# A change to a kernel

A Trainium2 kernel in Tile for eight cores. Each change is traced through the code before it is run; then its result is given, and at the end why.

## The inputs

From the reference program:

~~~python
D_MODEL = 1024
BATCH = 1
SEQ = 512
DEPTH = 2
N_MIXERS = 2
N_A_LAYERS = (DEPTH + 1) // 2
N_B_LAYERS = DEPTH // 2
SSM_GROUP = 16
SSM_GROUPS = D_MODEL // SSM_GROUP
SSM_STATE = 64
N_DIR = 2
DT_MIN = 1e-3
DT_MAX = 1e-1
CONV_WIDTH = 3
MEM_LEN = 256
XATTN_HEADS = 4
XATTN_HEAD_DIM = D_MODEL // XATTN_HEADS
D_FF = 4 * D_MODEL
EPS = 1e-6
kernel_name = "hybrid_s5_shortconv_encoder"
~~~

The reference program's inputs, by name, type and shape, before any split over the cores:

~~~text
x: bfloat16 [1, 512, 1024]
mem: bfloat16 [1, 256, 1024]
norm_mix: bfloat16 [2, 1024]
norm_xattn: bfloat16 [2, 1024]
norm_mem: bfloat16 [2, 1024]
norm_ffn: bfloat16 [2, 1024]
norm_final: bfloat16 [1024]
a_w_in: bfloat16 [1, 1024, 1024]
a_lambda_re: bfloat16 [1, 2, 64, 64]
a_lambda_im: bfloat16 [1, 2, 64, 64]
a_log_dt: bfloat16 [1, 2, 64]
a_b_re: bfloat16 [1, 2, 64, 64, 16]
a_b_im: bfloat16 [1, 2, 64, 64, 16]
a_c_re: bfloat16 [1, 2, 64, 16, 64]
a_c_im: bfloat16 [1, 2, 64, 16, 64]
a_d: bfloat16 [1, 64, 16]
a_w_glu: bfloat16 [1, 1024, 1024]
a_w_out: bfloat16 [1, 1024, 1024]
b_w_in: bfloat16 [1, 1024, 3072]
b_conv_w: bfloat16 [1, 3, 1024]
b_w_out: bfloat16 [1, 1024, 1024]
x_w_q: bfloat16 [2, 1024, 1024]
x_w_kv: bfloat16 [2, 1024, 2048]
x_w_o: bfloat16 [2, 1024, 1024]
f_w1: bfloat16 [2, 1024, 4096]
f_w2: bfloat16 [2, 4096, 1024]
~~~

## The kernel

This version passes the check below. Parts that the changes do not touch are left out, as marked.

~~~python
import math
from concourse import mybir
from concourse import masks
F32, BF16, F16 = mybir.dt.float32, mybir.dt.bfloat16, mybir.dt.float16
AF = mybir.ActivationFunctionType
OP = mybir.AluOpType
AX = mybir.AxisListType
ALL = ("core_a", "core_b", "hbm")
GROUPS = [list(range(8))]
EPS = 1e-6
MAGIC = 12582912.0
TWO_PI = 6.283185
HALF = 256
def input_shard_spec():
    col = (None, None, ALL)
    ssm = (None, None, ALL, None)
    ssm5 = (None, None, ALL, None, None)
    return {
        "x": col, "a_w_in": col, "a_w_glu": col, "a_w_out": col, "b_w_out": col,
        "x_w_o": col, "f_w1": col, "f_w2": (None, ALL, None),
        "x_w_q": (None, None, ("core_a", "core_b")),
        "a_lambda_re": ssm, "a_lambda_im": ssm, "a_log_dt": col,
# ... lines 23 to 27 left out
def kernel(tc, ins, outs):
# ... lines 29 to 34 left out
    with ExitStack() as st:
        cst = st.enter_context(tc.sbuf_pool(name="cst", bufs=1))
        wp = st.enter_context(tc.sbuf_pool(name="wp", bufs=1))
        wk = st.enter_context(tc.sbuf_pool(name="wk", bufs=2))
# ... lines 39 to 41 left out
        s5 = s5_scope.__enter__()
        def mm(shape=None, dt=F32):
            return pp.tile(shape or [128, 512], dt, name="mm", tag="mm", bufs=4)
        def mk(shape=None, dt=F32):
            return pp.tile(shape or [128, 512], dt, name="mk", tag="mk", bufs=1)
        def tr(shape, dt):
            return pp.tile(shape, dt, name="tr", tag="tr", bufs=2)
        def sm(shape, dt=F32):
            return pp.tile(shape, dt, name="sm", tag="sm", bufs=1)
        dma = nc.sync.dma_start
        V, S, G, T = nc.vector, nc.scalar, nc.gpsimd, nc.tensor
        gate = []
        def later(inst):
            for g in gate:
                tc.add_manual_dep(inst.ins, g.ins.name, mybir.DependencyInfo(
                    mybir.DependencyClass.Sync, mybir.DependencyReason.DATA), reason="load behind the exchange")
        def wload(name, src, n, parts=1, which=None, t=None):
            t = t or wp.tile([128, src.shape[0] // 128, n], BF16, name=name)
            v = src.rearrange("(k p) n -> p k n", p=128)
            kk = src.shape[0] // 128 // parts
            for i in which or range(parts):
                later(dma(out=t[:, i * kk:(i + 1) * kk], in_=v[:, i * kk:(i + 1) * kk]))
            return t
        PRE = S.preload_act_table_set
        PRE("natural_log_exp_and_others")
        xs = s5.tile([128, 4, 128], BF16, name="xs")
        gt = cst.tile([128, 128], BF16, name="gt")
        gt2 = cst.tile([128, 128], BF16, name="gt2")
        ldt = cst.tile([128, 2], BF16, name="ldt")
        V.memset(gt[:], 0.0)
        V.memset(gt2[:], 0.0)
        S.dma_start(out=xs[:], in_=ins["x"][0].rearrange("(b p) f -> p b f", p=128))
# ... lines 74 to 79 left out
        br = s5.tile([128, 8, 16], BF16, name="br")
        bi = s5.tile([128, 8, 16], BF16, name="bi")
        cr0 = s5.tile([128, 2, 64], BF16, name="cr0")
        ci0 = s5.tile([128, 2, 64], BF16, name="ci0")
# ... lines 84 to 88 left out
        db = s5.tile([128, 8, 16], BF16, name="db")
# ... lines 90 to 95 left out
        mem = cst.tile([128, 2, 1024], BF16, name="mem")
        w_k, w_v, w_q, w_o, w_1, w_2 = [], [], [], [], [], []
        def load_kv(i):
            w_k.append(wload(f"w_k{i}", ins["x_w_kv"][i][:, bass.ds(head * 256, 256)], 256))
            w_v.append(wload(f"w_v{i}", ins["x_w_kv"][i][:, bass.ds(head * 256 + 1024, 256)], 256))
        def load_layer(i):
            load_qo(i)
            load_1(i)
            load_2(i)
        def load_qo(i):
            w_q.append(wload(f"w_q{i}", ins["x_w_q"][i], 256))
            w_o.append(wload(f"w_o{i}", ins["x_w_o"][i], 128))
        def load_1(i):
            w_1.append(wload(f"w_1{i}", ins["f_w1"][i], 512, 2))
        def load_2(i):
            w_2.append(wload(f"w_2{i}", ins["f_w2"][i], 1024, 2))
        def warm(n):
            ps = mk()
            for _ in range(n):
                T.matmul(ps[:], idh[:], Zf[:, 0:512], start=True, stop=True)
        ET = mybir.EngineType
        order = tc.manual_schedule(engines={ET.PE, ET.Activation, ET.DVE})
        order.__enter__()
        idf = cst.tile([128, 128], F32, name="idf")
        masks.make_identity(nc, idf[:])
        idb = cst.tile([128, 128], BF16, name="idb")
        V.tensor_copy(idb[:], idf[:])
        idh = cst.tile([128, 128], F16, name="idh")
        V.tensor_copy(idh[:], idf[:])
        oneb = cst.tile([128, 1], BF16, name="oneb")
        V.memset(oneb[:], 1.0)
        epst = cst.tile([128, 1], F32, name="epst")
        V.memset(epst[:], EPS)
        halfpi = cst.tile([128, 1], F32, name="halfpi")
        V.memset(halfpi[:], math.pi / 2)
        ln16 = cst.tile([128, 1], F32, name="ln16")
        V.memset(ln16[:], -math.log(16.0))
        E = s5.tile([128, 18], F32, name="E")
# ... lines 134 to 139 left out
        K64 = s5.tile([128, 64], F32, name="K64")
        G.iota(K64[:], [[1, 64]], base=0, **io)
        Z = s5.tile([128, 8, 240], F16, name="Z")
        V.memset(Z[:], 0.0)
        SH = s5.tile([128, 352], F16, name="SH")
        G.memset(SH[:], 0.0)
        V.tensor_copy(SH[:, 112:240], idh[:])
        Zf = cst.tile([128, 512], F16, name="Zf")
        G.memset(Zf[:], 1.0)
        V.tensor_copy(Z[:, :, 112:128], idh[:].rearrange("p (g h) -> p g h", g=8))
        sent = []
        def allgather(stream, src, dst, pattern):
            with tc.collective(replica_groups=GROUPS, shared_outs=[dst], sems=1, stream=stream) as cc:
                (recv,) = cc.sems
                inc = cc.remote_dma_broadcast_einops(dst, src, remote_sem=recv, repeat=pattern)
                sent.append(cc.last_trigger)
                cc.wait_inc(recv, inc, acquire=[dst])
        def alltoall(stream, src, dst, pattern):
            with tc.collective(replica_groups=GROUPS, shared_outs=[dst], sems=1, stream=stream) as cc:
                (recv,) = cc.sems
                inc = cc.remote_dma_broadcast_einops(dst, src, remote_sem=recv, rearrange=pattern)
                sent.append(cc.last_trigger)
                cc.wait_inc(recv, inc, acquire=[dst])
        def norm_part(half, h, g, tag=""):
            w = h.shape[-1]
            pay = ex.tile([128, w // 2 + w // 128], F32, name=f"pay{half}{tag}", tag=f"pay{half}{tag}", bufs=1 if tag else None)
            sq = wk.tile([128, HALF], BF16, name="sq", tag="sq")
            S.activation(sq[:, 0:w], h, AF.Square)
            V.tensor_scalar(pay[:, 0:w // 2].bitcast(F16), h, g, None, op0=OP.mult)
            return pay, sq, w, tag
        def norm_send(half, part):
            pay, sq, w, tag = part
            nb = w // 128
            ps = sm([128, nb])
            for b in range(nb):
                T.matmul(ps[:, b:b + 1], sq[:, b * 128:(b + 1) * 128], oneb[:], start=True, stop=True)
            (S.copy if tag else V.tensor_copy)(pay[:, w // 2:], ps[:])
            ev = (e2 if tag else ex).tile([128, 8, w // 2 + nb], F32, name=f"ev{half}{tag}", tag=f"ev{half}{tag}", bufs=1)
            allgather(f"s{2 if tag == 'b' else half}", pay[:], ev[:], "R p f -> S p R f")
            return ev
        def send_norm(half, h, g):
            return norm_send(half, norm_part(half, h, g))
        def stats(ssv, nb, *powers, bias=0.0):
            t = wk.tile([128, nb], F32, name="sst", tag="sst", bufs=4)
            V.tensor_reduce(t[:], ssv.rearrange("p r b -> p b r"), axis=AX.X, op=OP.add)
            S.activation(t[:], t[:], AF.Ln, scale=1.0 / 1024, bias=epst[:])
            rs = []
            for power in powers:
                r = wk.tile([128, nb], F32, name="rst", tag="rst", bufs=6)
                S.activation(r[:], t[:], AF.Exp, scale=power, bias=bias)
                rs.append(r)
            return rs if len(rs) > 1 else rs[0]
        def rows(r, nb, name, ps=None):
            ps = tr([128, nb, 128], F32) if ps is None else ps
            for b in range(nb):
                T.transpose(ps[:, b, :], r[:, b:b + 1].to_broadcast([128, 128]), idf[:])
            t = wk.tile([128, HALF], F32, name=name, tag=name)[:, 0:nb * 128]
            S.activation(t, ps[:].rearrange("p b t -> p (b t)"), AF.Copy)
            return t
        def gathered(ps, w, rhs, n=8, col=slice(0, 128)):
            for k in range(n):
                T.matmul(ps, w[:, k, col], rhs(k), start=(k == 0), stop=(k == n - 1))
        def gains(src, name, alloc=None):
            gps = (alloc or tr)([128, 128], BF16)
            T.transpose(gps[:], src[:], idb[:])
            t = cst.tile([128, 128], F32, name=name)
            V.tensor_copy(t[:], gps[:])
            return t
        xps = tr([128, 4, 128], BF16)
        for b in range(4):
            T.transpose(xps[:, b, :], xs[:, b, :], idb[:])
        V.tensor_copy(gt[64:72, :].rearrange("g (r p) -> g r p", r=2), ldt[64:72, :].unsqueeze(2).to_broadcast([8, 2, 64]))
        gc0 = gains(gt, "gc0")
        h = [cst.tile([128, HALF], F32, name=f"h{c}") for c in range(2)]
        g_mix = [gc0[:, 32:33], gc0[:, 33:34]]
        evx = []
        xsq = wk.tile([128, 128], BF16, name="xsq", tag="xsq")
        for c in range(2):
            pay = ex.tile([128, HALF // 2 + 2], F32, name=f"pay{c}", tag=f"pay{c}")
            for b in range(2):
                S.activation(xsq[:], xs[:, 2 * c + b, :], AF.Square, accum_out=pay[:, HALF // 2 + b:HALF // 2 + b + 1])
            evx.append(pay)
        for c in range(2):
            pay = evx[c]
            S.activation(pay[:, 0:HALF // 2].bitcast(F16), xps[:, 2 * c:2 * c + 2, :].rearrange("p b t -> p (b t)"), AF.Copy, scale=g_mix[0])
            ev = ex.tile([128, 8, HALF // 2 + 2], F32, name=f"ev{c}", tag=f"ev{c}", bufs=1)
            allgather(f"s{c}", pay[:], ev[:], "R p f -> S p R f")
            evx[c] = ev
        gate[:] = sent[-2:]
        later(dma(out=mem[:], in_=ins["mem"][0].rearrange("(b p) f -> p b f", p=128)))
        load_kv(0)
        w_glu = wload("w_glu", ins["a_w_glu"][0], 128)
# ... lines 232 to 234 left out
        b_in = wp.tile([128, 3, 8, 128], BF16, name="b_in")
        b_out = None
        def b_in_load(s_):
            later(dma(out=b_in[:, s_], in_=ins["b_w_in"][0][:, bass.ds(pid * 128 + s_ * 1024, 128)].rearrange("(k p) n -> p k n", p=128)))
        lre, lim = gc0[:, 0:8], gc0[:, 8:16]
        sc = lambda n, w: s5.tile([128, 8, w], F32, name=n)
        s8 = lambda n: s5.tile([128, 8], F32, name=n)
        dt = s5.tile([128, 8], F32, name="dt")
# ... lines 243 to 250 left out
        alp = s5.tile([128, 8], F32, name="alp")
        tau = s5.tile([128, 8], F32, name="tau")
# ... lines 253 to 256 left out
        ang = s5.tile([128, 8, 18], F32, name="ang")
        rnd = s5.tile([128, 8, 18], F32, name="rnd")
        V.tensor_tensor(ang[:], Eb, tau[:].unsqueeze(2).to_broadcast([128, 8, 18]), op=OP.mult)
        V.tensor_tensor(mag[:], Eb, alp[:].unsqueeze(2).to_broadcast([128, 8, 18]), op=OP.mult)
        V.tensor_scalar(rnd[:], ang[:], MAGIC, MAGIC, op0=OP.add, op1=OP.subtract)
        V.tensor_tensor(ang[:], ang[:], rnd[:], op=OP.subtract)
        S.activation(mag[:], mag[:], AF.Exp)
        cps = tr([128, 2, 128], BF16)
        T.transpose(cps[:, 0, :], cr0[:].rearrange("q r p -> q (r p)"), idb[:])
        T.transpose(cps[:, 1, :], ci0[:].rearrange("q r p -> q (r p)"), idb[:])
        Cre = s5.tile([128, 8, 16], F16, name="Cre")
        nCim = s5.tile([128, 8, 16], F16, name="nCim")
        PRE("trig_and_small")
        sinp, cosp = sc("sinp", 18), sc("cosp", 18)
        S.activation(sinp[:], ang[:], AF.Sin, scale=TWO_PI)
        aang = s5.tile([128, 8, 18], F32, name="aang")
        S.activation(aang[:], ang[:], AF.Abs)
        S.activation(cosp[:], aang[:], AF.Sin, scale=-TWO_PI, bias=halfpi[:])
        rot = s5.tile([128, 8, 64], F32, name="rot")
        rrd = s5.tile([128, 8, 64], F32, name="rrd")
        V.tensor_tensor(rot[:], K64[:].unsqueeze(1).to_broadcast([128, 8, 64]), ang[:, :, 17:18].to_broadcast([128, 8, 64]), op=OP.mult)
        V.tensor_scalar(rrd[:], rot[:], MAGIC, MAGIC, op0=OP.add, op1=OP.subtract)
        V.tensor_tensor(rot[:], rot[:], rrd[:], op=OP.subtract)
        sinr = s5.tile([128, 8, 64], F16, name="sinr")
        cosr = s5.tile([128, 8, 64], F16, name="cosr")
        S.activation(sinr[:], rot[:], AF.Sin, scale=TWO_PI)
        arot = rrd
        S.activation(arot[:], rot[:], AF.Abs)
        S.activation(cosr[:], arot[:], AF.Sin, scale=-TWO_PI, bias=halfpi[:])
        PRE("natural_log_exp_and_others")
        CZ = s5.tile([128, 2, 2, 8, 16], F16, name="CZ")
        G.memset(CZ[:], 0.0)
        S.activation(Cre[:], cps[:, 0, :].rearrange("q (g h) -> q g h", g=8), AF.Copy)
        S.activation(nCim[:], cps[:, 1, :].rearrange("q (g h) -> q g h", g=8), AF.Copy, scale=-1.0)
        are, aim = [s5.tile([128, 8, 16], F16, name=n) for n in ("are", "aim")]
        ar1, ai1 = s5.tile([128, 8], F32, name="ar1"), s5.tile([128, 8], F32, name="ai1")
        V.tensor_tensor(ai1[:], mag[:, :, 16], sinp[:, :, 16], op=OP.mult)
        V.tensor_tensor(aim[:], mag[:, :, 0:16], sinp[:, :, 0:16], op=OP.mult)
        V.tensor_tensor(ar1[:], mag[:, :, 16], cosp[:, :, 16], op=OP.mult)
        V.tensor_tensor(are[:], mag[:, :, 0:16], cosp[:, :, 0:16], op=OP.mult)
        a1i = ai1[:]
        V.tensor_scalar(am1[:], ar1[:], -1.0, None, op0=OP.add)
# ... lines 299 to 307 left out
        def cmul(eng, o_re, o_im, xr, xi, yr, yi, shape, tag, neg=False, mid=None):
            t = []
            for n in range(2):
                big = s5.tile([128, 2, 6 if len(shape) == 4 else 8] + shape[2:], F16, name=f"{tag}{n}", tag=f"{tag}{n}", bufs=1)[:, :, 0:shape[1]]
                t += [big[:, 0], big[:, 1]]
            eng.tensor_tensor(t[0], xr, yr, op=OP.mult)
            eng.tensor_tensor(t[1], xi, yi, op=OP.mult)
            eng.tensor_tensor(o_re, t[0], t[1], op=OP.add if neg else OP.subtract)
            if mid:
                mid()
            eng.tensor_tensor(t[2], xr, yi, op=OP.mult)
            eng.tensor_tensor(t[3], xi, yr, op=OP.mult)
            return eng.tensor_tensor(o_im, t[2], t[3], op=OP.subtract if neg else OP.add)
        Bre = s5.tile([128, 8, 16], F16, name="Bre")
        Bim = s5.tile([128, 8, 16], F16, name="Bim")
        q3 = lambda t: t[:].unsqueeze(2).to_broadcast([128, 8, 16])
        rs = [stats(evx[c][:, :, HALF // 2:], 2, -0.5) for c in range(2)]
        cmul(V, Bre[:], Bim[:], q3(qre), q3(qim), br[:], bi[:], [128, 8, 16], "rq")
        dec = s5.tile([128, 8, 64], F32, name="dec")
        G.tensor_copy(dec[:], mag[:, :, 17:18].to_broadcast([128, 8, 64]))
        G.memset(dec[:, :, 0:1], 0.0)
        psu = []
        for c in range(2):
            ps = mm()
            gathered(ps[:, 0:HALF], w_in, lambda k: evx[c][:, k, 0:HALF // 2].bitcast(F16))
            psu.append(ps)
        rx = [rows(rs[c], 2, "rb") for c in range(2)]
        mss = cst.tile([128, 2], F32, name="mss")
        msq = wk.tile([128, 1024], BF16, name="msq", tag="mh", bufs=1)
        def mem_sq(b):
            S.activation(msq[:], mem[:, b, :], AF.Square, accum_out=mss[:, b:b + 1])
        usb = s5.tile([128, 8, 64], F16, name="usb")
        def put_u():
            for c in range(2):
                V.tensor_tensor(usb[:, :, c * 32:(c + 1) * 32].rearrange("p j k -> p k j"),
                                psu[c][:, 0:HALF].rearrange("p (k j) -> p k j", j=8),
                                rx[c][:].rearrange("p (k j) -> p k j", j=8), op=OP.mult)
        sh4 = [128, 8, 8, 16]
        pw = lambda t, o, gs: t[:, :, o:o + 8].unsqueeze(3).to_broadcast(sh4)[:, gs]
        vec = lambda t, gs: t[:].unsqueeze(2).to_broadcast(sh4)[:, gs]
        WTre = s5.tile(sh4, F16, name="WTre")
        WTim = s5.tile(sh4, F16, name="WTim")
        Cr = s5.tile(sh4, F16, name="Cr")
        nCi = s5.tile(sh4, F16, name="nCi")
        def cpart(gs):
            cmul(G, Cr[:, gs], nCi[:, gs], pw(are, 8, gs), pw(aim, 8, gs), vec(Cre, gs), vec(nCim, gs),
                 [128, gs.stop - gs.start, 8, 16], "pt", neg=True)
        for eng, tag, gs in ((G, "pt", slice(6, 8)), (V, "rv", slice(0, 6))):
            last = cmul(eng, WTre[:, gs], WTim[:, gs], pw(are, 0, gs), pw(aim, 0, gs), vec(Bre, gs), vec(Bim, gs),
                 [128, gs.stop - gs.start, 8, 16], tag, mid=put_u if eng is V else None)
            if eng is G:
                last_g = last
        dg = s5.tile([128, 8, 16], BF16, name="dg")
        with tc.issue_after(last_g.ins):
            G.tensor_tensor(dg[:], db[:], idf[:, 112:128].unsqueeze(1).to_broadcast([128, 8, 16]), op=OP.mult)
            for n, t in enumerate((Cre, nCim)):
                G.tensor_copy(CZ[0:64, 0, n], t[0:64])
                G.tensor_copy(CZ[64:128, 1, n], t[64:128])
        cpart(slice(0, 4))
        cpart(slice(4, 8))
        Win = []
        def win(t):
            o = s5.tile([128, 8, 128], F16, name=f"Win{len(Win)}")
            ps = mm([128, 8, 128], F16)
            for g in range(8):
                T.transpose(ps[:, g, :], t[:, g].rearrange("p j h -> p (j h)"), idh[:])
            S.activation(o[:], ps[:], AF.Copy)
            Win.append(o)
        win(WTre)
        psU = mm([128, 8, 64])
        for g in range(8):
            for j in range(8):
                T.matmul(psU[:, g, :], Z[:, g, (7 - j) * 16:(7 - j) * 16 + 128], usb[:, j, :], start=(j == 0), stop=(j == 7))
        U = s5.tile([128, 8, 64], F16, name="U")
        V.tensor_copy(U[:], psU[:])
        mem_sq(0)
        mem_sq(1)
        rm = cst.tile([128, 2], F32, name="rm")
        S.activation(rm[:], mss[:], AF.Ln, scale=1.0 / 1024, bias=epst[:])
        S.activation(rm[:], rm[:], AF.Exp, scale=-0.5)
        win(WTim)
        gc = gains(gt2, "gc", mk)
        memT = cst.tile([128, 8, 256], BF16, name="memT")
        memps = []
        for k2, al in enumerate((mk, mm)):
            ps = al([128, 4, 256], BF16)
            for k in range(4):
                for b in range(2):
                    T.transpose(ps[:, k, b * 128:(b + 1) * 128], mem[:, b, (k2 * 4 + k) * 128:(k2 * 4 + k + 1) * 128], idb[:])
            memps.append(ps)
        def mem_evac(k2):
            V.tensor_copy(memT[:, k2 * 4:(k2 + 1) * 4, :], memps[k2][:])
        mem_evac(0)
        mem_evac(1)
        w16 = []
        for n in range(2):
            ps = mm([128, 8, 64])
            for g in range(8):
                T.matmul(ps[0:64, g, 1:64], Win[n][:, g, 0:64], U[:, g, 0:63], start=True, stop=True)
                T.matmul(ps[64:128, g, 1:64], Win[n][:, g, 64:128], U[:, g, 63:0:-1], start=True, stop=True)
            o = s5.tile([128, 8, 64], F16, name=f"w16{n}")
            G.memset(o[:, :, 0:1], 0.0)
            (V.tensor_copy if n else S.copy)(o[:, :, 1:64], ps[:, :, 1:64])
            w16.append(o)
        psF = mm([128, 2, 8, 16])
        T.matmul(psF[:, 0], idb[:], dg[:], start=True, stop=False)
        for r in range(2):
            for g in range(8):
# ... lines 416 to 419 left out
        Fs = s5.tile([128, 2, 8, 16], F16, name="Fs")
        S.activation(Fs[:], psF[:], AF.Copy)
        s3 = [128, 8, 64]
        ta = lambda n, dt_=F16: s5.tile(s3, dt_, name=n, tag=n, bufs=1)
# ... lines 424 to 434 left out
        V.tensor_tensor_scan(f2(hr), f2(dec), f2(wr), 0.0, op0=OP.mult, op1=OP.add)
        V.tensor_tensor_scan(f2(hi_), f2(dec), f2(wi), 0.0, op0=OP.mult, op1=OP.add)
        sr, si = ta("sr"), ta("si")
        q1, q2, q3_, q4 = ta("p1"), ta("p2"), ta("p3"), ta("p4")
        for gs in (slice(0, 4), slice(4, 8)):
# ... lines 440 to 450 left out
        mh = ml = None
        def gained(i, ks, low=False):
            for k in ks:
                S.activation(mh[:, k, :], memT[:, k, :], AF.Copy, scale=g_mem[i][:, k:k + 1])
                if low:
                    lows(i, (k,))
        def lows(i, ks):
            for k in ks:
                V.scalar_tensor_tensor(ml[:, k, :], memT[:, k, :], g_mem[i][:, k:k + 1], mh[:, k, :], op0=OP.mult, op1=OP.subtract)
        def new_gained():
            nonlocal mh, ml
            mh = wk.tile([128, 8, 256], F16, name="mh", tag="mh", bufs=1)
            ml = wk.tile([128, 8, 256], F16, name="ml", tag="ml", bufs=1)
        kv = [tuple(cst.tile([128, 2, 256], F16, name=f"{n}{i}") for n in ("kh", "kl", "vv")) for i in range(2)]
        kps, vps = {}, {}
        def k_mm(i, d, low):
            if not low:
                kps[d] = (mk if d == 0 else tr)([128, 256], F32)
            for k in range(8):
                T.matmul(kps[d][:], w_k[i][:, k, d * 128:(d + 1) * 128], (ml if low else mh)[:, k, :],
                         start=(k == 0 and not low), stop=(k == 7 and low))
        def k_out(i, d):
            kh, kl, vv = kv[i]
            kf = wk.tile([128, 256], F32, name="kf", tag="kf")
            V.tensor_tensor(kf[:], kps[d][:], rmb[:], op=OP.mult)
            S.activation(kh[:, d, :], kf[:], AF.Copy)
            G.tensor_tensor(kl[:, d, :], kf[:], kh[:, d, :], op=OP.subtract)
        def v_mm(i, b, ks=range(8)):
            if ks[0] == 0:
                vps[b] = (mm if i == 0 else mk)([128, 256])
            for k in ks:
                T.matmul(vps[b][:], mh[:, k, b * 128:(b + 1) * 128], w_v[i][:, k, :], start=(k == 0), stop=(k == 7))
        def v_out(i, b):
            S.activation(kv[i][2][:, b, :], vps[b][:], AF.Copy, scale=rm[:, b:b + 1])
        new_gained()
        gained(0, range(3))
        M = s5.tile([128, 8, 128], F16, name="M")
        for j4 in range(2):
            ps = mm([128, 4, 8, 16])
            for jj in range(4):
                j = j4 * 4 + jj
                T.matmul(ps[:, jj], SH[:, 112 + (7 - j) * 16:240 + (7 - j) * 16], Fs[:, 0], start=True, stop=False)
                T.matmul(ps[:, jj], SH[:, 112 - j * 16:240 - j * 16], Fs[:, 1], start=False, stop=True)
            S.activation(M[:].rearrange("p g (j h) -> p j g h", j=8)[:, j4 * 4:(j4 + 1) * 4], ps[:], AF.Copy)
        gained(0, range(3, 8))
        rmb = rows(rm, 2, "rmb")
        k_mm(0, 0, False)
        k_mm(0, 1, False)
        zT = s5.tile([64, 8, 8, 16], F16, name="zT")
# ... lines 500 to 512 left out
        for c in range(2):
            t = cst.tile([128, HALF], F16, name=f"z{c}")
            V.tensor_copy(t[:].rearrange("p (k j) -> p j k", j=8), zps[:, :, c * 32:(c + 1) * 32])
            z.append(t)
            e = ex.tile([128, 8, HALF], F16, name=f"eg{c}", tag=f"eg{c}")
            allgather(f"s{c}", t[:], e[:], "R p f -> S p R f")
            evz.append(e)
        v_mm(0, 0)
        v_mm(0, 1)
        lows(0, range(4, 8))
        k_mm(0, 0, True)
        v_out(0, 0)
        v_out(0, 1)
        dgf = cst.tile([128, 128], BF16, name="dgf")
        S.activation(dgf[:], idf[:], AF.Copy, scale=g_fin)
        hf = [cst.tile([128, HALF], F16, name=f"hf{c}") for c in range(2)]
        dgw = cst.tile([128, 3, 128], BF16, name="dgw")
# ... lines 530 to 534 left out
        for c in range(2):
            ps = mm()
            gathered(ps[:, 0:HALF], w_glu, lambda k: evz[c][:, k, :])
            th = wk.tile([128, HALF], F16, name="th", tag="th")
            S.activation(th[:], ps[:, 0:HALF], AF.Tanh, scale=0.5)
            z2 = ex.tile([128, HALF], F16, name=f"z2{c}", tag=f"pl{c}")
            V.scalar_tensor_tensor(z2[:], th[:], 1.0, z[c][:], op0=OP.add, op1=OP.mult)
            e = ex.tile([128, 8, HALF], F16, name=f"eg{c}", tag=f"eg{c}")
            allgather(f"s{c}", z2[:], e[:], "R p f -> S p R f")
            evg.append(e)
        PRE("natural_log_exp_and_others")
        k_mm(0, 1, True)
        k_out(0, 0)
        k_out(0, 1)
        new_gained()
        gained(1, range(3))
        s5_scope.__exit__(None, None, None)
        wp = st.enter_context(tc.sbuf_pool(name="wp1", bufs=1, reuse_waits="tile"))
        e2 = st.enter_context(tc.sbuf_pool(name="e2", bufs=1, reuse_waits="tile"))
        def xattn_send(i, c, fill=None):
            sq = wk.tile([128, HALF], BF16, name="sq", tag="sq")
            S.activation(sq[:], h[c][:], AF.Square)
            fill() if fill else warm(3)
            ps = sm([128, 2])
            for b in range(2):
                T.matmul(ps[:, b:b + 1], sq[:, b * 128:(b + 1) * 128], oneb[:], start=True, stop=True)
            pay = e2.tile([128, 2, 128], F16, name=f"qp{c}", tag=f"qp{c}")
            V.tensor_scalar(pay[:], h[c][:].rearrange("p (e t) -> p e t", e=2), g_xat[i], None, op0=OP.mult)
            rep = e2.tile([128, 4, 2, 65], F32, name=f"qr{c}", tag=f"qr{c}", bufs=1)
            V.tensor_copy(rep[:, :, :, 0:64], pay[:].bitcast(F32).unsqueeze(1).to_broadcast([128, 4, 2, 64]))
            V.tensor_copy(rep[:, :, :, 64:65], ps[:].unsqueeze(1).unsqueeze(3).to_broadcast([128, 4, 2, 1]))
            ev = e2.tile([128, 8, 65], F32, name=f"qe{c}", tag=f"qe{c}", bufs=1)
            alltoall(f"s{c}", rep[:].rearrange("p a e t -> p (a e) t"), ev[:], "R p S f -> S p R f")
            return ev
        gate[:] = sent[-2:-1]
        b_in_load(0)
        qe = []
        for c in range(2):
            ps = mm()
            gathered(ps[:, 0:HALF], w_out, lambda k: evg[c][:, k, :])
            V.scalar_tensor_tensor(h[c][:], ps[:, 0:HALF], 0.5, h[c][:], op0=OP.mult, op1=OP.add)
            qe.append(xattn_send(0, c))
            if c == 0:
                gained(1, range(3, 6))
        gained(1, range(6, 8))
        gate[:] = sent[-1:]
        b_in_load(1)
        def b_out_load():
            nonlocal b_out
            b_out = wload("b_out", ins["b_w_out"][0], 128)
        def attention(i, qe, kv):
            kh, kl, vv = kv
            p_, out_ = [], []
            def start(c):
                return stats(qe[c][:, :, 64:65], 1, -0.5, bias=ln16[:])
            def query(c):
                ps = mm([128, 2, 128])
                for d in range(2):
                    for k in range(8):
                        T.matmul(ps[:, d, :], w_q[i][:, k, d * 128:(d + 1) * 128], qe[c][:, k, 0:64].bitcast(F16), start=(k == 0), stop=(k == 7))
                return ps
            def split(ps):
                qh = wk.tile([128, 2, 128], F16, name="qh", tag="qh")
                ql = wk.tile([128, 2, 128], F16, name="ql", tag="ql")
                S.activation(qh[:], ps[:], AF.Copy)
                V.tensor_tensor(ql[:], ps[:], qh[:], op=OP.subtract)
                return qh, ql
            def scores(q):
                qh, ql = q
                ps = mm()
                n = 0
                for a_, b_ in ((qh, kh), (ql, kh), (qh, kl)):
                    for d in range(2):
                        T.matmul(ps[:, 0:256], a_[:, d, :], b_[:, d, :], start=(n == 0), stop=(n == 5))
                        n += 1
                return ps
            def weights(ps, r16):
                mx = wk.tile([128, 1], F32, name="mx", tag="mx")
                V.reduce_max(mx[:], ps[:, 0:256], axis=AX.X)
                nm = wk.tile([128, 1], F32, name="nm", tag="nm")
                V.scalar_tensor_tensor(nm[:], mx[:], -1.0, r16[:], op0=OP.mult, op1=OP.mult)
                pe = wk.tile([128, 256], F16, name="pe", tag="pe")
                sm_ = wk.tile([128, 1], F32, name="smx", tag="smx")
                S.activation(pe[:], ps[:, 0:256], AF.Exp, scale=r16[:], bias=nm[:], accum_out=sm_[:])
                V.reciprocal(sm_[:], sm_[:])
                pn = wk.tile([128, 256], F16, name="pn", tag="pn")
                V.tensor_scalar(pn[:], pe[:], sm_[:], None, op0=OP.mult)
                return pn
            def turned(pn):
                pt = tr([128, 2, 128], F16)
                for b in range(2):
                    T.transpose(pt[:, b, :], pn[:, b * 128:(b + 1) * 128], idh[:])
                pts = wk.tile([128, 2, 128], F16, name="pts", tag="pts")
                V.tensor_copy(pts[:], pt[:])
                return pts
            def send_o(c, pts):
                ps = mm([128, 2, 128])
                for d in range(2):
                    for b in range(2):
                        T.matmul(ps[:, d, :], vv[:, b, d * 128:(d + 1) * 128], pts[:, b, :], start=(b == 0), stop=(b == 1))
                o = ex.tile([128, 2, 128], F16, name=f"o{c}", tag=f"pl{c}")
                S.activation(o[:], ps[:], AF.Copy)
                e = ex.tile([128, 8, 2, 128], F16, name=f"eg{c}", tag=f"eg{c}")
                allgather(f"s{c}", o[:].rearrange("p d t -> p (d t)"), e[:].rearrange("p r d t -> p r (d t)"), "R p f -> S p R f")
                out_.append(e)
# ... lines 640 to 658 left out
        def xattn_out(i, c, e):
            ps = mm([128, 2, 128])
            for k in range(8):
                T.matmul(ps[:], w_o[i][:, k, :], e[:, (k // 2) * 2:(k // 2) * 2 + 2, k % 2, :], start=(k == 0), stop=(k == 7))
            V.tensor_tensor(h[c][:], ps[:].rearrange("p e t -> p (e t)"), h[c][:], op=OP.add)
        def up(i, c, ev, a, ms):
            for m in ms:
                ps = mm()
                gathered(ps[:, 0:HALF], w_1[i], lambda k: ev[:, k, 0:HALF // 2].bitcast(F16), col=slice(m * 128, (m + 1) * 128))
                rl = wk.tile([128, HALF], F16, name="rl", tag="rl")
                S.activation(rl[:], ps[:, 0:HALF], AF.Relu)
                V.tensor_tensor(a[:, m, :], rl[:], rl[:], op=OP.mult)
        def down(i, c, a, mid={}, lo=0, hi=HALF, tag=""):
            w = hi - lo
            n = 512 // w
            part = e2.tile([128, 8, w], BF16, name=f"pt{c}{tag}", tag=f"pt{c}{tag}", bufs=1)
# ... lines 675 to 690 left out
            rv = e2.tile([128, 8, w], BF16, name=f"rv{c}{tag}", tag=f"rv{c}{tag}", bufs=1)
            alltoall(f"s{c + (lo > 0)}", part[:], rv[:], "R p S f -> S p R f")
            return rv
        def mlp_sum(rv, w=HALF):
            ps = mm()
            for r in range(8):
                T.matmul(ps[:, 0:w], idb[:], rv[:, r, :], start=(r == 0), stop=(r == 7))
            return ps
        def mlp_add(c, ps, r2, lo=0, hi=HALF, dst=None):
            w = hi - lo
            t = wk.tile([128, HALF], F32, name="mt", tag="mt")
            V.tensor_tensor(t[:, 0:w], ps[:, 0:w], r2[:, lo:hi], op=OP.mult)
            V.tensor_tensor(h[c][:, lo:hi] if dst is None else dst, t[:, 0:w], h[c][:, lo:hi], op=OP.add)
        def mlp_out(c, rv, r2, lo=0, hi=HALF, dst=None):
            mlp_add(c, mlp_sum(rv, hi - lo), r2, lo, hi, dst)
        def attn_ffn(i, qe):
            oe = attention(i, qe, kv[i])
            if i == 0:
                lows(1, range(4))
            ev = []
            xattn_out(i, 0, oe[0])
            part = norm_part(0, h[0][:], g_ffn[i])
            if i == 0:
                v_mm(1, 1)
            else:
                warm(3)
            ev.append(norm_send(0, part))
            if i == 0:
                v_out(1, 1)
            xattn_out(i, 1, oe[1])
            part = norm_part(1, h[1][:], g_ffn[i])
            if i == 0:
                k_mm(1, 0, False)
            else:
                warm(3)
            ev.append(norm_send(1, part))
            if i == 0:
                gate[:] = sent[-1:]
                b_out_load()
                load_qo(1)
                w_1.append(wload("w_11", ins["f_w1"][1], 512, 2, (0,)))
                lows(1, range(4, 8))
            else:
                warm(1)
            a = [e2.tile([128, 4, HALF], BF16, name="a", tag="a", bufs=2) for c in range(2)]
            st0 = stats(ev[0][:, :, HALF // 2:], 2, -1.0)
            up(i, 0, ev[0], a[0], range(4))
            st1 = stats(ev[1][:, :, HALF // 2:], 2, -1.0)
            up(i, 1, ev[1], a[1], range(1))
            rv0 = down(i, 0, a[0])
            if i == 0:
                gate[:] = sent[-1:]
                wload("w_11", ins["f_w1"][1], 512, 2, (1,), w_1[1])
            r20 = rows(st0, 2, "rb")
            up(i, 1, ev[1], a[1], range(1, 4))
            mlp_out(0, rv0, r20, dst=hf[0][:] if i else None)
            return a[1], st1
        zc = cst.tile([128, 514], F16, name="zc")
        G.memset(zc[:, 0:1], 0.0)
        G.memset(zc[:, 513:514], 0.0)
        def conv_in(ps, ev, s_, ks=range(8)):
            w = ps.shape[-1]
            for k in ks:
                T.matmul(ps, b_in[:, s_, k, :], ev[:, k, 0:w // 2].bitcast(F16), start=(k == 0), stop=(k == 7))
        def conv_z(v, b, r, lo):
            w = v.shape[-1]
            vr = wk.tile([128, HALF], F32, name="vr", tag="vr")
            V.tensor_tensor(vr[:, 0:w], v, r, op=OP.mult)
            V.tensor_tensor(zc[:, 1 + lo:1 + lo + w], b, vr[:, 0:w], op=OP.mult)
        def conv(c):
            ps = mm()
            for t_ in range(3):
                o = c * HALF + t_
                T.matmul(ps[:, 0:HALF], dgw[:, t_, :], zc[:, o:o + HALF], start=(t_ == 0), stop=(t_ == 2))
            return ps
        def conv_send(c, ps):
            zp = ex.tile([128, HALF], F16, name=f"zp{c}", tag=f"pl{c}")
            V.tensor_tensor(zp[:], ps[:, 0:HALF], gcs[c][:], op=OP.mult)
            e = ex.tile([128, 8, HALF], F16, name=f"eg{c}", tag=f"eg{c}")
            allgather(f"s{c}", zp[:], e[:], "R p f -> S p R f")
            ecv.append(e)
        ecv = []
        gcs = [wk.tile([128, HALF], F32, name="gcc", tag="gcc") for _ in range(2)]
# ... lines 774 to 776 left out
        def send_first():
            evc[0] = norm_send(0, part)
# ... lines 779 to 782 left out
        ps = mlp_sum(rva, 128)
# ... lines 784 to 789 left out
        ra, rb = stats(evc[0][:, :, HALF // 2:], 2, -1.0, -0.5)
        ps = mlp_sum(rvb, 128)
        mlp_add(1, ps, r21, 128, HALF)
        pb = norm_part(1, h[1][:, 128:HALF], g_mix[1], "b")
        ra, rb = rows(ra, 2, "rc"), rows(rb, 2, "rd")
# ... lines 795 to 812 left out
        rb = rows(rb_, 1, "rc")
# ... lines 814 to 823 left out
        qe = []
# ... lines 825 to 832 left out
        def fin_part(hf):
            sq = wk.tile([128, HALF], BF16, name="sq", tag="sq")[:, 0:hf.shape[-1]]
            S.activation(sq, hf, AF.Square)
            return hf, sq
        def fin_send(c, part, lo, hi):
# ... lines 838 to 845 left out
            pay = ex.tile([128, 65 * nb], F32, name=f"fp{c}{lo}", tag=f"fp{c}{lo}", bufs=1)
            V.tensor_copy(pay[:, 0:64 * nb].bitcast(F16), pt[:].rearrange("p b f -> p (b f)"))
            S.copy(pay[:, 64 * nb:], ps[:])
            ev = e2.tile([128, 8, 65 * nb], F32, name=f"fe{c}{lo}", tag=f"fe{c}{lo}", bufs=1)
            allgather(f"s{c + (lo > 0)}", pay[:], ev[:], "R p f -> S p R f")
            return ev
        def emit(c, ev, lo, b, r, eng):
            tag = "pt0" if c == 0 else "pt1a" if lo == 0 else "rv1b"
            w = HALF if c == 0 else 128
            if (c, lo) not in outs_:
                outs_[c, lo] = e2.tile([128, 8, w], BF16, name=tag, tag=tag, bufs=1)[:].rearrange("p r (b f) -> p (r b) f", f=128)
# ... lines 857 to 868 left out
        def send_first():
            evf[0] = fin_send(0, part0, 0, HALF)
# ... lines 871 to 882 left out
        rb = stats(eb[:, :, 64:], 1, -0.5)
# ... lines 884 to 886 left out
~~~

## The check

Each version is built for the chip and then run in the instruction-level simulator with its race detector on. The run must end, and the outputs must be finite and agree with the reference within bounds. A version can fail by a data race, a semaphore race, a deadlock, NaN or inf, wrong values, a read of memory that it has not written, or a refusal by the build. The simulator fills memory that was never written with NaN and refuses most reads of bytes that still belong to an earlier tile. Tile gives a tile its slot at its first write; tiles of one tag take their slots in the order in which the code first writes them, while other ready work may be reordered; a deadlock over slots is found when the kernel is built. The race detector takes semaphore waits and drains, with what follows from them, as order. Queue order serves between TensorE's matmuls and transposes, except in the row-tile case below; on another engine it does not order a compute instruction's write after an earlier compute instruction's read, whatever the distance. It also counts as data races, when nothing orders them, two engines on one PSUM bank and 32-partition quadrant, reads included; two matmuls from different row tiles of one tiling mode into one bank and quadrant; and two Pool instructions in which different Q7 cores both read or both write the same 16 partitions, the cores being counted from each operand's start partition. A wait on an engine's compute instruction covers its earlier compute instructions. Most reads of SBUF or PSUM bytes last written under another tensor's name are refused, padding included.

## Change 1, to the kernel above

~~~diff
--- before.py
+++ after.py
@@ -140,13 +140,12 @@
         K64 = s5.tile([128, 64], F32, name="K64")
         G.iota(K64[:], [[1, 64]], base=0, **io)
         Z = s5.tile([128, 8, 240], F16, name="Z")
-        V.memset(Z[:], 0.0)
+        G.memset(Z[:], 0.0)
         SH = s5.tile([128, 352], F16, name="SH")
         G.memset(SH[:], 0.0)
         V.tensor_copy(SH[:, 112:240], idh[:])
         Zf = cst.tile([128, 512], F16, name="Zf")
         G.memset(Zf[:], 1.0)
-        V.tensor_copy(Z[:, :, 112:128], idh[:].rearrange("p (g h) -> p g h", g=8))
         sent = []
         def allgather(stream, src, dst, pattern):
             with tc.collective(replica_groups=GROUPS, shared_outs=[dst], sems=1, stream=stream) as cc:
@@ -203,7 +202,7 @@
             gps = (alloc or tr)([128, 128], BF16)
             T.transpose(gps[:], src[:], idb[:])
             t = cst.tile([128, 128], F32, name=name)
-            V.tensor_copy(t[:], gps[:])
+            (S.copy if alloc else V.tensor_copy)(t[:], gps[:])
             return t
         xps = tr([128, 4, 128], BF16)
         for b in range(4):
@@ -218,13 +217,11 @@
             pay = ex.tile([128, HALF // 2 + 2], F32, name=f"pay{c}", tag=f"pay{c}")
             for b in range(2):
                 S.activation(xsq[:], xs[:, 2 * c + b, :], AF.Square, accum_out=pay[:, HALF // 2 + b:HALF // 2 + b + 1])
-            evx.append(pay)
-        for c in range(2):
-            pay = evx[c]
             S.activation(pay[:, 0:HALF // 2].bitcast(F16), xps[:, 2 * c:2 * c + 2, :].rearrange("p b t -> p (b t)"), AF.Copy, scale=g_mix[0])
             ev = ex.tile([128, 8, HALF // 2 + 2], F32, name=f"ev{c}", tag=f"ev{c}", bufs=1)
             allgather(f"s{c}", pay[:], ev[:], "R p f -> S p R f")
-            evx[c] = ev
+            evx.append(ev)
+        warm(8)
         gate[:] = sent[-2:]
         later(dma(out=mem[:], in_=ins["mem"][0].rearrange("(b p) f -> p b f", p=128)))
         load_kv(0)
@@ -261,9 +258,6 @@
         V.tensor_scalar(rnd[:], ang[:], MAGIC, MAGIC, op0=OP.add, op1=OP.subtract)
         V.tensor_tensor(ang[:], ang[:], rnd[:], op=OP.subtract)
         S.activation(mag[:], mag[:], AF.Exp)
-        cps = tr([128, 2, 128], BF16)
-        T.transpose(cps[:, 0, :], cr0[:].rearrange("q r p -> q (r p)"), idb[:])
-        T.transpose(cps[:, 1, :], ci0[:].rearrange("q r p -> q (r p)"), idb[:])
         Cre = s5.tile([128, 8, 16], F16, name="Cre")
         nCim = s5.tile([128, 8, 16], F16, name="nCim")
         PRE("trig_and_small")
@@ -276,18 +270,10 @@
         rrd = s5.tile([128, 8, 64], F32, name="rrd")
         V.tensor_tensor(rot[:], K64[:].unsqueeze(1).to_broadcast([128, 8, 64]), ang[:, :, 17:18].to_broadcast([128, 8, 64]), op=OP.mult)
         V.tensor_scalar(rrd[:], rot[:], MAGIC, MAGIC, op0=OP.add, op1=OP.subtract)
-        V.tensor_tensor(rot[:], rot[:], rrd[:], op=OP.subtract)
-        sinr = s5.tile([128, 8, 64], F16, name="sinr")
-        cosr = s5.tile([128, 8, 64], F16, name="cosr")
-        S.activation(sinr[:], rot[:], AF.Sin, scale=TWO_PI)
-        arot = rrd
-        S.activation(arot[:], rot[:], AF.Abs)
-        S.activation(cosr[:], arot[:], AF.Sin, scale=-TWO_PI, bias=halfpi[:])
-        PRE("natural_log_exp_and_others")
+        G.tensor_tensor(rot[:], rot[:], rrd[:], op=OP.subtract)
+        V.tensor_copy(Z[:, :, 112:128], idh[:].rearrange("p (g h) -> p g h", g=8))
         CZ = s5.tile([128, 2, 2, 8, 16], F16, name="CZ")
         G.memset(CZ[:], 0.0)
-        S.activation(Cre[:], cps[:, 0, :].rearrange("q (g h) -> q g h", g=8), AF.Copy)
-        S.activation(nCim[:], cps[:, 1, :].rearrange("q (g h) -> q g h", g=8), AF.Copy, scale=-1.0)
         are, aim = [s5.tile([128, 8, 16], F16, name=n) for n in ("are", "aim")]
         ar1, ai1 = s5.tile([128, 8], F32, name="ar1"), s5.tile([128, 8], F32, name="ai1")
         V.tensor_tensor(ai1[:], mag[:, :, 16], sinp[:, :, 16], op=OP.mult)
@@ -295,6 +281,9 @@
         V.tensor_tensor(ar1[:], mag[:, :, 16], cosp[:, :, 16], op=OP.mult)
         V.tensor_tensor(are[:], mag[:, :, 0:16], cosp[:, :, 0:16], op=OP.mult)
         a1i = ai1[:]
+        areX, aimX = [s5.tile([128, 7, 8, 16], F16, name=n) for n in ("areX", "aimX")]
+        for o_, i_ in ((aimX, aim), (areX, are)):
+            S.activation(o_[:], i_[:, 0:7, 0:8].unsqueeze(3).to_broadcast([128, 7, 8, 16]), AF.Copy)
         V.tensor_scalar(am1[:], ar1[:], -1.0, None, op0=OP.add)
         t8 = s8("t8")
         V.tensor_tensor(tmp8[:], a1i, lim, op=OP.mult)
@@ -308,7 +297,7 @@
         def cmul(eng, o_re, o_im, xr, xi, yr, yi, shape, tag, neg=False, mid=None):
             t = []
             for n in range(2):
-                big = s5.tile([128, 2, 6 if len(shape) == 4 else 8] + shape[2:], F16, name=f"{tag}{n}", tag=f"{tag}{n}", bufs=1)[:, :, 0:shape[1]]
+                big = s5.tile([128, 2, (4 if eng is G else 7) if len(shape) == 4 else 8] + shape[2:], F16, name=f"{tag}{n}", tag=f"{tag}{n}", bufs=1)[:, :, 0:shape[1]]
                 t += [big[:, 0], big[:, 1]]
             eng.tensor_tensor(t[0], xr, yr, op=OP.mult)
             eng.tensor_tensor(t[1], xi, yi, op=OP.mult)
@@ -321,7 +310,13 @@
         Bre = s5.tile([128, 8, 16], F16, name="Bre")
         Bim = s5.tile([128, 8, 16], F16, name="Bim")
         q3 = lambda t: t[:].unsqueeze(2).to_broadcast([128, 8, 16])
-        rs = [stats(evx[c][:, :, HALF // 2:], 2, -0.5) for c in range(2)]
+        PRE("natural_log_exp_and_others")
+        sx = s5.tile([128, 4], F32, name="sx")
+        rsx = s5.tile([128, 4], F32, name="rsx")
+        for c in range(2):
+            V.tensor_reduce(sx[:, 2 * c:2 * c + 2], evx[c][:, :, HALF // 2:].rearrange("p r b -> p b r"), axis=AX.X, op=OP.add)
+        S.activation(sx[:], sx[:], AF.Ln, scale=1.0 / 1024, bias=epst[:])
+        S.activation(rsx[:], sx[:], AF.Exp, scale=-0.5)
         cmul(V, Bre[:], Bim[:], q3(qre), q3(qim), br[:], bi[:], [128, 8, 16], "rq")
         dec = s5.tile([128, 8, 64], F32, name="dec")
         G.tensor_copy(dec[:], mag[:, :, 17:18].to_broadcast([128, 8, 64]))
@@ -331,11 +326,12 @@
             ps = mm()
             gathered(ps[:, 0:HALF], w_in, lambda k: evx[c][:, k, 0:HALF // 2].bitcast(F16))
             psu.append(ps)
-        rx = [rows(rs[c], 2, "rb") for c in range(2)]
-        mss = cst.tile([128, 2], F32, name="mss")
-        msq = wk.tile([128, 1024], BF16, name="msq", tag="mh", bufs=1)
-        def mem_sq(b):
-            S.activation(msq[:], mem[:, b, :], AF.Square, accum_out=mss[:, b:b + 1])
+        cps = sm([128, 2, 128], BF16)
+        T.transpose(cps[:, 0, :], cr0[:].rearrange("q r p -> q (r p)"), idb[:])
+        T.transpose(cps[:, 1, :], ci0[:].rearrange("q r p -> q (r p)"), idb[:])
+        S.activation(Cre[:], cps[:, 0, :].rearrange("q (g h) -> q g h", g=8), AF.Copy)
+        S.activation(nCim[:], cps[:, 1, :].rearrange("q (g h) -> q g h", g=8), AF.Copy, scale=-1.0)
+        rx = [rows(rsx[:, 2 * c:2 * c + 2], 2, "rb") for c in range(2)]
         usb = s5.tile([128, 8, 64], F16, name="usb")
         def put_u():
             for c in range(2):
@@ -352,11 +348,10 @@
         def cpart(gs):
             cmul(G, Cr[:, gs], nCi[:, gs], pw(are, 8, gs), pw(aim, 8, gs), vec(Cre, gs), vec(nCim, gs),
                  [128, gs.stop - gs.start, 8, 16], "pt", neg=True)
-        for eng, tag, gs in ((G, "pt", slice(6, 8)), (V, "rv", slice(0, 6))):
-            last = cmul(eng, WTre[:, gs], WTim[:, gs], pw(are, 0, gs), pw(aim, 0, gs), vec(Bre, gs), vec(Bim, gs),
-                 [128, gs.stop - gs.start, 8, 16], tag, mid=put_u if eng is V else None)
-            if eng is G:
-                last_g = last
+        gs = slice(7, 8)
+        last_g = cmul(G, WTre[:, gs], WTim[:, gs], pw(are, 0, gs), pw(aim, 0, gs), vec(Bre, gs), vec(Bim, gs), [128, 1, 8, 16], "pt")
+        gs = slice(0, 7)
+        cmul(V, WTre[:, gs], WTim[:, gs], areX[:], aimX[:], vec(Bre, gs), vec(Bim, gs), [128, 7, 8, 16], "rv", mid=put_u)
         dg = s5.tile([128, 8, 16], BF16, name="dg")
         with tc.issue_after(last_g.ins):
             G.tensor_tensor(dg[:], db[:], idf[:, 112:128].unsqueeze(1).to_broadcast([128, 8, 16]), op=OP.mult)
@@ -367,38 +362,30 @@
         cpart(slice(4, 8))
         Win = []
         def win(t):
-            o = s5.tile([128, 8, 128], F16, name=f"Win{len(Win)}")
             ps = mm([128, 8, 128], F16)
             for g in range(8):
                 T.transpose(ps[:, g, :], t[:, g].rearrange("p j h -> p (j h)"), idh[:])
-            S.activation(o[:], ps[:], AF.Copy)
+            o = s5.tile([128, 8, 128], F16, name=f"Win{len(Win)}")
             Win.append(o)
-        win(WTre)
+            return o, ps
+        o, ps = win(WTre)
+        S.activation(o[:], ps[:], AF.Copy)
+        gc = gains(gt2, "gc", mk)
+        PRE("trig_and_small")
+        sinr = s5.tile([128, 8, 64], F16, name="sinr")
+        cosr = s5.tile([128, 8, 64], F16, name="cosr")
+        S.activation(sinr[:], rot[:], AF.Sin, scale=TWO_PI)
+        arot = rrd
+        S.activation(arot[:], rot[:], AF.Abs)
+        S.activation(cosr[:], arot[:], AF.Sin, scale=-TWO_PI, bias=halfpi[:])
         psU = mm([128, 8, 64])
         for g in range(8):
             for j in range(8):
                 T.matmul(psU[:, g, :], Z[:, g, (7 - j) * 16:(7 - j) * 16 + 128], usb[:, j, :], start=(j == 0), stop=(j == 7))
         U = s5.tile([128, 8, 64], F16, name="U")
         V.tensor_copy(U[:], psU[:])
-        mem_sq(0)
-        mem_sq(1)
-        rm = cst.tile([128, 2], F32, name="rm")
-        S.activation(rm[:], mss[:], AF.Ln, scale=1.0 / 1024, bias=epst[:])
-        S.activation(rm[:], rm[:], AF.Exp, scale=-0.5)
-        win(WTim)
-        gc = gains(gt2, "gc", mk)
-        memT = cst.tile([128, 8, 256], BF16, name="memT")
-        memps = []
-        for k2, al in enumerate((mk, mm)):
-            ps = al([128, 4, 256], BF16)
-            for k in range(4):
-                for b in range(2):
-                    T.transpose(ps[:, k, b * 128:(b + 1) * 128], mem[:, b, (k2 * 4 + k) * 128:(k2 * 4 + k + 1) * 128], idb[:])
-            memps.append(ps)
-        def mem_evac(k2):
-            V.tensor_copy(memT[:, k2 * 4:(k2 + 1) * 4, :], memps[k2][:])
-        mem_evac(0)
-        mem_evac(1)
+        o, ps = win(WTim)
+        V.tensor_copy(o[:], ps[:])
         w16 = []
         for n in range(2):
             ps = mm([128, 8, 64])
@@ -407,8 +394,15 @@
                 T.matmul(ps[64:128, g, 1:64], Win[n][:, g, 64:128], U[:, g, 63:0:-1], start=True, stop=True)
             o = s5.tile([128, 8, 64], F16, name=f"w16{n}")
             G.memset(o[:, :, 0:1], 0.0)
-            (V.tensor_copy if n else S.copy)(o[:, :, 1:64], ps[:, :, 1:64])
+            S.copy(o[:, :, 1:64], ps[:, :, 1:64])
             w16.append(o)
+        memT = cst.tile([128, 8, 256], BF16, name="memT")
+        for k2, al in enumerate((mk, mm)):
+            ps = al([128, 4, 256], BF16)
+            for k in range(4):
+                for b in range(2):
+                    T.transpose(ps[:, k, b * 128:(b + 1) * 128], mem[:, b, (k2 * 4 + k) * 128:(k2 * 4 + k + 1) * 128], idb[:])
+            S.copy(memT[:, k2 * 4:(k2 + 1) * 4, :], ps[:])
         psF = mm([128, 2, 8, 16])
         T.matmul(psF[:, 0], idb[:], dg[:], start=True, stop=False)
         for r in range(2):
@@ -482,8 +476,6 @@
                 T.matmul(vps[b][:], mh[:, k, b * 128:(b + 1) * 128], w_v[i][:, k, :], start=(k == 0), stop=(k == 7))
         def v_out(i, b):
             S.activation(kv[i][2][:, b, :], vps[b][:], AF.Copy, scale=rm[:, b:b + 1])
-        new_gained()
-        gained(0, range(3))
         M = s5.tile([128, 8, 128], F16, name="M")
         for j4 in range(2):
             ps = mm([128, 4, 8, 16])
@@ -492,10 +484,8 @@
                 T.matmul(ps[:, jj], SH[:, 112 + (7 - j) * 16:240 + (7 - j) * 16], Fs[:, 0], start=True, stop=False)
                 T.matmul(ps[:, jj], SH[:, 112 - j * 16:240 - j * 16], Fs[:, 1], start=False, stop=True)
             S.activation(M[:].rearrange("p g (j h) -> p j g h", j=8)[:, j4 * 4:(j4 + 1) * 4], ps[:], AF.Copy)
-        gained(0, range(3, 8))
-        rmb = rows(rm, 2, "rmb")
-        k_mm(0, 0, False)
-        k_mm(0, 1, False)
+        new_gained()
+        gained(0, range(8))
         zT = s5.tile([64, 8, 8, 16], F16, name="zT")
         for g4 in range(2):
             ps = mm([64, 4, 128])
@@ -517,12 +507,14 @@
             e = ex.tile([128, 8, HALF], F16, name=f"eg{c}", tag=f"eg{c}")
             allgather(f"s{c}", t[:], e[:], "R p f -> S p R f")
             evz.append(e)
+        k_mm(0, 0, False)
+        k_mm(0, 1, False)
         v_mm(0, 0)
-        v_mm(0, 1)
         lows(0, range(4, 8))
-        k_mm(0, 0, True)
-        v_out(0, 0)
-        v_out(0, 1)
+        mss = cst.tile([128, 2], F32, name="mss")
+        rm = cst.tile([128, 2], F32, name="rm")
+        for b in range(2):
+            S.activation(WTre[:].bitcast(BF16).rearrange("p g j h -> p (g j h)"), mem[:, b, :], AF.Square, accum_out=mss[:, b:b + 1])
         dgf = cst.tile([128, 128], BF16, name="dgf")
         S.activation(dgf[:], idf[:], AF.Copy, scale=g_fin)
         hf = [cst.tile([128, HALF], F16, name=f"hf{c}") for c in range(2)]
@@ -543,9 +535,17 @@
             allgather(f"s{c}", z2[:], e[:], "R p f -> S p R f")
             evg.append(e)
         PRE("natural_log_exp_and_others")
-        k_mm(0, 1, True)
-        k_out(0, 0)
-        k_out(0, 1)
+        S.activation(rm[:], mss[:], AF.Ln, scale=1.0 / 1024, bias=epst[:])
+        S.activation(rm[:], rm[:], AF.Exp, scale=-0.5)
+        v_mm(0, 1)
+        k_mm(0, 0, True)
+        rmb = None
+        def rest():
+            nonlocal rmb
+            k_mm(0, 1, True)
+            rmb = rows(rm, 2, "rmb")
+        v_out(0, 0)
+        v_out(0, 1)
         new_gained()
         gained(1, range(3))
         s5_scope.__exit__(None, None, None)
@@ -573,8 +573,10 @@
             ps = mm()
             gathered(ps[:, 0:HALF], w_out, lambda k: evg[c][:, k, :])
             V.scalar_tensor_tensor(h[c][:], ps[:, 0:HALF], 0.5, h[c][:], op0=OP.mult, op1=OP.add)
-            qe.append(xattn_send(0, c))
+            qe.append(xattn_send(0, c, None if c else rest))
             if c == 0:
+                k_out(0, 0)
+                k_out(0, 1)
                 gained(1, range(3, 6))
         gained(1, range(6, 8))
         gate[:] = sent[-1:]
~~~

### Trace

1. Diff in order.
   - Z: memset moves from DVE to Pool, and the idh copy into Z[:, :, 112:128] moves down.
   - `gains`: ACT evacuates when `alloc` is given.
   - The two evx loops fuse, and `warm(8)` follows (tag mk).
   - `cps` moves from tag tr to tag sm, with Cre/nCim after it.
   - sinr/cosr move behind win(WTre). The rot subtract goes to Pool. areX/aimX are new.
   - cmul scratch: 4 rows on Pool, 7 on DVE. The split becomes 1 and 7 groups.
   - `rs` becomes sx/rsx.
   - mem_sq, rm and memT move later. msq (tag mh) goes, and WTre's bytes serve instead.
   - w16, memT and Win evacuations change engine.
   - new_gained/gained(0), k_mm, v_mm, rm and rmb move.
   - `k_mm(0, 1, True)` and `rows(rm, ...)` go into `rest`, passed to xattn_send(0, 0). k_out follows it.

2. Z: does anything read it half built? Pool clears all [128, 8, 240], DVE copies columns 112:128, and the psU matmuls read Z[:, g, (7-j)*16:(7-j)*16+128]. For j=0 that is 112:240, for j=7 it is 0:128. The memset and copy cover these, and both precede the reads in the code, so Tile's dependencies order them.

3. Fused loop: trip c=0 writes pay columns 128 and 129 by accumulation and 0:128 by the Copy, then sends. Trip c=1 does the same with pay1. xps and g_mix exist before the loop, and `evx.append(ev)` leaves two entries as before. `warm(8)` reads idh and Zf, both written earlier, and writes an mk tile that nobody reads.

4. Are the cps bytes read where written? [128, 2, 128] BF16 is 512 bytes in the single sm slot. The two transposes fill both halves before the ACT copies of Cre and nCim read them. The next visible sm users, norm_send and xattn_send, come much later.

5. rot: the Pool subtract reads rot and rrd and writes rot, all F32 in SBUF, which is legal for Pool. Later `arot = rrd` is overwritten by ACT after the Pool read; that is a dependency on one tile, which Tile tracks. The consumers of sinr/cosr fall partly in lines 424 to 434, left out, after both new writes.

6. areX/aimX hold 7*8*16 elements. The source `i_[:, 0:7, 0:8]` equals pw(are, 0, slice(0, 7)) before its broadcast. cmul on DVE takes 7 of 7 scratch rows. Pool takes 1 of 4, then cpart 4 of 4. The WTre groups 0 to 6 and 7 are complete. The tags "rv" and "pt" each belong to one engine, so each tag keeps one shape.

7. sx: trip 0 fills columns 0:2, trip 1 fills 2:4; Ln and Exp cover 4. rows slices rsx[:, 0:2] and [:, 2:4], and inside `r[:, b:b + 1]` is valid on an AP. The PRE before Ln selects the log-exp set, and a wrong set is in any case prevented by the inserted load, as the Trainium skill's ScalarE page states.

8. WTre as scratch: 8*8*16 = 1024 F16 elements, viewed as 1024 BF16, against mem[:, b, :] of 1024. Its last reader in the printed lines, win(WTre), is earlier, and s5 is still open. mss columns 0 and 1 are written before rm's Ln. rm is then written before v_out and rows(rm).

9. PSUM slots around the GLU: vps[0] holds an mm slot until v_out, two more go to the GLU trips and one to vps[1], which is four of four. kps[0] holds mk until k_out(0, 0). xattn_send(0, 0) calls rest in place of warm(3), so no mk tile is requested in between there. kps[1] holds one tr slot, and rows in rest takes the other. No cycle shows in these lines.

10. Which ml does rest read? The body of k_mm is `(ml if low else mh)[:, k, :]`, looked up when called. new_gained does `nonlocal mh, ml` and rebinds both to fresh tiles, tag ml having bufs=1. Before the change the order was k_mm(0, 1, True), k_out, then new_gained().

11. After the change, by hand: lows(0, range(4, 8)) writes the layer 0 ml, call it mlA; k_mm(0, 0, True) reads mlA. v_out follows, then new_gained() binds ml to mlB and mh to mhB, and gained(1, range(3)) writes mhB[0:3] only, since `low` is False. `rest` is merely defined up to here.

12. Then the loop reaches c=0: `xattn_send(0, c, None if c else rest)` runs `fill()`, so `k_mm(0, 1, True)` executes with ml = mlB. For k=0 the matmul takes moving operand mlB[:, 0, :], for k=4 mlB[:, 4, :], for k=7 mlB[:, 7, :]. Has anything written mlB by then?

13. The printed writers of ml are in lows. Those for layer 1 are `lows(1, range(4))` and `lows(1, range(4, 8))` inside attn_ffn(0), which needs qe and so comes after both trips. gained(1, range(3, 6)) comes after rest and omits low. No printed line between new_gained() and rest writes mlB, and there is no left-out block in that stretch.

14. So eight matmuls read a tile with no writer before them. A dependency on a later lows(1) cannot arise, since that is a write after this read. The mlB bytes at best are the single ml slot, last written under mlA. The read is therefore of bytes belonging to another tile or never written under this name. Even if it returned mlA's bytes the check refuses it, so wrong values are not reached first.

15. Could the read be saved by kps? kps[1] was opened by k_mm(0, 1, False), so that side is sound. Nor does closure capture help: rest binds neither ml nor k_mm's operand early. `nonlocal rmb` itself is legal because `rmb = None` is assigned in the kernel.

16. Weighing: steps 2 to 9 close. The fault of steps 10 to 14 is fixed by program order and met on every schedule. The forecast is a refused read of an unwritten ml tile. Less likely, the builder itself stops on a tile read before its first write gave it a slot, or slot handling ends in a cycle.

Verdict before the run: it reads memory that it has not written, or goes out of bounds (chance of passing: 4 in 100).

### Result

The version read memory that it had not written, or went out of bounds.

~~~text
concourse.bass_interp.WorkerFailure: Worker process crashed during simulation: 1 (exit code 1), 3 (exit code 1), 4 (exit code 1), 6 (exit code 1), 7 (exit code 1), 8 (exit code 1)
Worker 1 raised RuntimeError: Attempt to read data for sbuf tensor ml_839 (id: 148) accessed memory that's potentially conflicting with
- ml_671 (line 457, id: 129)
(The other workers' errors are in this exception's `raised`, and on stderr.)
~~~

## Trying a fix

Step 14 found this: ml_839 is the tile the second `new_gained()` binds and `rest` reads through `k_mm(0, 1, True)`; ml_671 is layer 0's, whose bytes it meets. `rest` must read ml_671, and only afterwards may the name ml move to the new tile.

~~~diff
--- before.py
+++ after.py
@@ -542,10 +542,11 @@
         rmb = None
         def rest():
-            nonlocal rmb
+            nonlocal rmb, ml
             k_mm(0, 1, True)
+            ml = wk.tile([128, 8, 256], F16, name="ml", tag="ml", bufs=1)
             rmb = rows(rm, 2, "rmb")
         v_out(0, 0)
         v_out(0, 1)
-        new_gained()
+        mh = wk.tile([128, 8, 256], F16, name="mh", tag="mh", bufs=1)
         gained(1, range(3))
         s5_scope.__exit__(None, None, None)
~~~

Now `rest` reads the ml that lows(0, ...) wrote, and lows(1, ...) first writes the next one later, after `k_mm(0, 1, True)`. All printed readers of the layer 0 mh precede its replacement. No slot or byte is added, and kps[1] and the rows tile fill the two tr slots. The remaining risk is a fault that the refused read hid, in the moved evacuations or in left-out lines. Chance of passing: 86 in 100.

The patched version passed the check.

The run confirms that the message is gone and that no second fault shows; the patched version was not run on a chip. The patch removes the refused read: `k_mm(0, 1, True)` now reads the tile under the name by which it was written. By the printed code the bytes read are the same as before, so the patch quiets the check and likely changes no value on a chip. `rest` stays deferred and the rest of change 1 stands. That `lows(0, ...)` fills rows 0 to 3 of the layer 0 tile rests on left-out lines, since only `lows(0, range(4, 8))` is printed. The edits of the patch were tested only together.

## Why change 1 failed

The rule comes from the check: most reads of bytes last written under another tensor's name are refused, even where both tiles have tag `ml`, bufs=1 and one shape, and so one slot. Before the change these lines were protected by their order: `k_mm(0, 1, True)` was called ahead of the second `new_gained()`, so its late lookup of `ml` still found the layer 0 tile.

On a chip (not run) the slot would still hold the layer 0 values. `k_mm(0, 0, True)` precedes on the same TensorE and reads all eight k of that tile, and nothing printed rewrites it before `lows(1, range(4))`. The values would likely be the intended ones, so by the code only the checker objects.

The trace in hindsight. The forecast of the trace was right, and steps 10 to 14 decided it. Recounted: 512 bytes for `cps`, 1024 elements for the `WTre` view, four mm slots, eight matmuls. Step 5 rests on left-out lines for the consumers of `sinr` and `cosr`; step 9 cannot see the left-out `zps` block. Step 14 left open whether the bytes were another tile's or never written; the message settles the former. Step 16 also left open that the builder might stop first; it did not, since the simulation started. The patched version passed with the remaining parts of the change in place, so no second fault hid behind the refused read.

To carry over. When a call is deferred into a closure such as `rest`, list each variable it looks up when called and check whether a rebinding, here `new_gained()`, now falls between the call's old place and its new one, so that the call would use another tile, possibly one with no writer yet.
